# A change to a kernel

A Trainium2 kernel in raw Bass. Each change is traced through the code before it is run; then its result is given, and at the end why.

## The inputs

From the reference program:

~~~python
D_MODEL = 1024
BATCH = 1
SEQ = 256
DEPTH = 2
HEAD_DIM = 64
N_HEADS = D_MODEL // HEAD_DIM
H_DSA = N_HEADS // 2
H_FOX = N_HEADS - H_DSA
D_LATENT = D_MODEL // 8
H_IDX = 8
D_IDX = 64
TOPK_MAX = 256
Q_BLOCK = 128
D_FF = ((8 * D_MODEL // 3 + 127) // 128) * 128
N_BUCKETS = 32
MAX_DISTANCE = 128
EPS = 1e-6
NEG = -1e30
kernel_name = 'hybrid_dsa_fox_macaron'
_drawn_inputs = setup_inputs
def setup_inputs(seed: int = 0) -> dict:
    key = jax.random.key(seed)
    ks = jax.random.split(key, 20)
    in_width = H_DSA * HEAD_DIM + D_LATENT + H_IDX * D_IDX + D_IDX + H_IDX + 3 * H_FOX * HEAD_DIM + H_FOX
    f32 = jnp.float32
    def nrm(k, shape, fan_in):
        return jax.random.normal(k, shape, f32) * (fan_in ** -0.5)
    def gain(k, shape):
        return 1.0 + 0.05 * jax.random.normal(k, shape, f32)
    return {
        'x': jax.random.normal(ks[0], (BATCH, SEQ, D_MODEL), f32),
        'ffn1_norm': gain(ks[1], (DEPTH, D_MODEL)),
        'ffn1_gate': nrm(ks[2], (DEPTH, D_MODEL, D_FF), D_MODEL),
        'ffn1_up': nrm(ks[3], (DEPTH, D_MODEL, D_FF), D_MODEL),
        'ffn1_down': nrm(ks[4], (DEPTH, D_FF, D_MODEL), D_FF),
        'mix_norm': gain(ks[5], (DEPTH, D_MODEL)),
        'w_in': nrm(ks[6], (DEPTH, D_MODEL, in_width), D_MODEL),
        'b_forget': 2.0 + 3.0 * jax.random.uniform(ks[7], (DEPTH, H_FOX), f32),
        'ckv_norm': gain(ks[8], (DEPTH, D_LATENT)),
        'w_uk': nrm(ks[9], (DEPTH, D_LATENT, H_DSA, HEAD_DIM), D_LATENT),
        'w_uv': nrm(ks[10], (DEPTH, D_LATENT, H_DSA, HEAD_DIM), D_LATENT),
        'w_out': nrm(ks[11], (DEPTH, D_MODEL, D_MODEL), D_MODEL),
        'ffn2_norm': gain(ks[12], (DEPTH, D_MODEL)),
        'ffn2_gate': nrm(ks[13], (DEPTH, D_MODEL, D_FF), D_MODEL),
        'ffn2_up': nrm(ks[14], (DEPTH, D_MODEL, D_FF), D_MODEL),
        'ffn2_down': nrm(ks[15], (DEPTH, D_FF, D_MODEL), D_FF),
        'rel_bias': 0.5 * jax.random.normal(ks[16], (N_BUCKETS, H_DSA), f32),
        'final_norm': gain(ks[17], (D_MODEL,)),
    }
def setup_inputs(seed=0):
    import zlib
    import numpy as np
    out = dict(_drawn_inputs(seed))
    spreads = {}
    factors = {}
    for name, (base, spread) in spreads.items():
        noise = np.random.default_rng([zlib.crc32(name.encode()), seed]).standard_normal(out[name].shape)
        drawn = base * np.exp(spread * noise) if base else spread * noise
        out[name] = __import__('jax').numpy.asarray(drawn.astype(out[name].dtype))
    for name, factor in factors.items():
        out[name] = (out[name] * factor).astype(out[name].dtype)
    return out
~~~

## The kernel

This version passes the check below. Parts that the changes do not touch are left out, as marked.

~~~python
from contextlib import ExitStack
import numpy as np
import concourse.bass as bass
from concourse import mybir
F32 = mybir.dt.float32
F32R = mybir.dt.float32r
BF16 = mybir.dt.bfloat16
ALU = mybir.AluOpType
ACT = mybir.ActivationFunctionType
P = 128
D = 1024
S = 256
S3 = 3 * P
DEPTH = 2
NB = S // P
KT = D // P
HD = 64
NH = 8
# ... lines 19 to 21 left out
NBUCKET = 32
# ... lines 23 to 27 left out
SCALE = HD ** -0.5
W_SCALE = NH ** -0.5
UNIT = 1024
FRONT = 2 * UNIT
CHUNK = 3 * UNIT
MIXC = 12
LC = 2 * NF + MIXC
# ... lines 35 to 41 stand in the diff
NEXT = [(MIX_USED[0], MIX_USED[1][0]), ((FRONT, UNIT), FRONT)] * (DEPTH - 1) + [(MIX_USED[0], MIX_USED[1][0]), ((0, 0), 0)]
KI, QI, KA, QA, FX = 0, 1, 5, 9, 13
NFEAT = 21
NQI = KA - QI
NTILE = 1 + NFEAT - QA
# ... lines 47 to 59 stand in the diff
            return ctx.enter_context(nc.sbuf_tensor(name, shape, dt))
        def sems(names):
            return [ctx.enter_context(nc.semaphore(n)) for n in names.split()]
# ... lines 63 to 67 left out
        xhi, xlo = xboth[:, :, 0:S], xboth[:, :, S:2 * S]
        ones = sb("ones", [P, P])
        diag = sb("diag", [P, NB, P])
# ... lines 71 to 78 stand in the diff
        mhalf = sb("mhalf", [P, NB])
        gains_all = sb("gains_all", [P, DEPTH, NG])
        fgain = sb("fgain", [P, D])
# ... lines 82 to 86 left out
        cst = sb("cst", [P, NC])
        nident = sb("nident", [P, P], BF16)
        bias = sb("bias", [P, NH, S])
        feat = sb("feat", [P, NFEAT, S])
        xn = feat[:, NFEAT - 9:NFEAT - 1, :].rearrange("p a t -> p (a t)").rearrange("p (b d) -> p b d", b=NB)
# ... lines 92 to 98 stand in the diff
        mz = sb("mz", [P, NB, NH])
        ez = sb("ez", [P, NB, NH])
        lz = sb("lz", [P, NB, NH])
# ... lines 102 to 105 left out
        chi = sb("chi", [P, S], F32R)
        clo = sb("clo", [P, S], F32R)
        score = sb("score", [P, S3])
        top8 = sb("top8", [P, NB, 8])
        drop = sb("drop", [P, S3], BF16)
        lg = sb("lg", [P, 4, S3])
# ... lines 112 to 115 left out
        pr = sb("pr", [P, 4, S3])
        relu = pr
        prT = sb("prT", [P, 2, S3])
# ... lines 119 to 123 left out
        warm = sb("warm", [P, NB])
        spare = sb("spare", [P, 2 * NB])
        ident = cst[:, C_ID:C_ID + P]
# ... lines 127 to 135 stand in the diff
        ps = ctx.enter_context(nc.psum_tensor("ps", [P, 8, 512], F32))
        GU = 4
        ROWS_FFN, ROWS_MIX = 2, 7
        CB = 2
        KIB = 0
        TABB = 3
        WARMB = 6
        WFB = 3
        SUM, CUMQ = 1, S
        LOGB, TURNB, PVB, FILLB, VALB = 6, 5, 4, 2, 0
        NPAIR = NH
        front_in, back_in = sems("front_in0 front_in1"), sems("back_in0 back_in1")
        lead_in, x_in = sems("lead_in0 lead_in1"), sems("x_in0 x_in1")
        lead_hi, id_in = sems("lead_hi id_in")
        table_in, const_in, rb_in, gain_in, fgain_in = sems("table_in const_in rb_in gain_in fgain_in")
        table_out, bias_in, out_done = sems("table_out bias_in out_done")
        half_set, nident_set, rb_set, tab_mm, tab_sb = sems(
            "half_set nident_set rb_set tab_mm tab_sb")
        hi_front, hi_back = sems("hi_front hi_back")
        w_front, w_back = sems("w_front w_back")
# ... lines 156 to 167 stand in the diff
        wft_out, wf_mm, cn_out, chi_out, clo_out = sems("wft_out wf_mm cn_out chi_out clo_out")
        idx_mm, relu_out, score_out, top_step, drop_out = sems("idx_mm relu_out score_out top_step drop_out")
        va_mm, va_out, vf_mm, vf_out = sems("va_mm va_out vf_mm vf_out")
        qk_mm, lg_out, mt_out, nm_out, pr_out = sems("qk_mm lg_out mt_out nm_out pr_out")
        tr_mm, prT_out, pv_mm = sems("tr_mm prT_out pv_mm")
        rinv_out, prn_out, othi_out, otlo_out = sems("rinv_out prn_out othi_out otlo_out")
        (fin_out,) = sems("fin_out")
# ... lines 175 to 182 left out
        def _(sp):
            sp.dma_start(X[:, 0, :], x[:, 0, :]).then_inc(x_in[0], 16)
            sp.dma_start(X[:, 1, :], x[:, 1, :]).then_inc(x_in[1], 16)
            for g in range(2):
                sp.dma_start(raw[:, 0, g * UNIT:(g + 1) * UNIT], stream[0, :, g * UNIT:(g + 1) * UNIT]).then_inc(lead_in[g], 16)
            def load_front(s, i):
                sp.dma_start(raw[:, s, 0:FRONT], stream[bass.ds(i * 2 + s, 1), :, 0:FRONT].rearrange(
                    "a p n -> (a p) n")).then_inc(front_in[s], 16)
            def load_back(s, i):
                sp.dma_start(raw[:, s, FRONT:CHUNK], stream[bass.ds(i * 2 + s, 1), :, FRONT:CHUNK].rearrange(
                    "a p n -> (a p) n")).then_inc(back_in[s], 16)
            def reload(i):
                for s in range(2):
                    sp.wait_ge(w_front, (i * 2 + s - 1) * 2)
                    load_front(s, i)
                    sp.wait_ge(w_back, i * 2 + s - 1)
                    load_back(s, i)
            load_front(1, 0)
            load_back(0, 0)
# ... lines 202 to 219 stand in the diff
                    at = slice(j * 512, (j + 1) * 512)
                    sp.wait_ge(fin_out, 2 * b + j + 1)
                    sp.dma_start(out[b, :, at], xn[:, b, at]).then_inc(out_done, 16)
            sp.wait_ge(out_done, 16 * NB * 2)
        @block.gpsimd
        def _(pool):
# ... lines 226 to 233 left out
            def share(l, hh):
                n, s = l * 2 * NH + hh + 1, hh % 4
                pool.wait_ge(pr_out, n)
                nc.gpsimd.tensor_tensor(rinv[:, :, hh], rsum[:, :, hh], mone[:, :], ALU.pow).then_inc(rinv_out, 1)
                pool.wait_ge(rinv_out, n)
                for b, at, m in ((0, slice(0, P), P), (1, slice(P, S3), S)):
                    t = nc.gpsimd.tensor_tensor(pr[:, s, at], pr[:, s, at], rinv[:, b, hh:hh + 1].to_broadcast([P, m]),
                                                ALU.mult)
                t.then_inc(prn_out, 1)
            pool.wait_ge(rb_in, 16)
            pool.wait_ge(table_in, 16)
            nc.gpsimd.tensor_copy(rbhi, rb).then_inc(rb_set, 1)
            nc.gpsimd.tensor_copy(onehot_r, onehot).then_inc(rb_set, 1)
            pool.wait_ge(rb_set, 2)
            nc.gpsimd.tensor_tensor(rblo, rb, rbhi.bitcast(F32), ALU.subtract).then_inc(rb_set, 1)
# ... lines 249 to 259 stand in the diff
            power(DEPTH * 3)
        @block.scalar
        def _(act):
            def split_front(l, k, i=0, used=FRONT):
                act.wait_ge(front_in[k % 2], front_arrivals(l, k, i))
                for at in (slice(0, used // 2), slice(used // 2, used)):
                    nc.scalar.copy(whi[:, k % 2, at], raw[:, k % 2, at]).then_inc(hi_front, 1)
            def split_back(l, k, i=0, used=UNIT):
# ... lines 268 to 274 left out
            def norm(n, g, l, first=False):
                squares(n, 0)
                for k in range(KT):
                    if k % 2 == 0:
                        act.wait_ge(xt_mm, n * (KT // 2) + (k // 2 + 1))
                    nc.scalar.mul(xhi[:, k, :], ps[:, 4 + k // 2, S * (k % 2):S * (k % 2) + S],
                                  gains_all[:, l, g + k:g + k + 1]).then_inc(xhi_out, 1)
                if first:
                    act.wait_ge(lead_in[1], 16)
                    nc.scalar.copy(whi[:, 0, UNIT:FRONT], raw[:, 0, UNIT:FRONT]).then_inc(hi_front, 2)
# ... lines 285 to 287 left out
            def ffn(l, phase):
                k0 = phase * (NF + MIXC)
                def step(f, i=0, back=UNIT, front=FRONT):
                    s, n = f % 2, l * (2 * NF) + i * 2 + (phase * NF + f)
# ... lines 292 to 306 left out
                    if front:
                        act.wait_ge(front_done, n + 1)
                        split_front(l, k0 + f + 2, i, front)
# ... lines 310 to 320 stand in the diff
            def mix(l):
                def front(m):
                    split_front(l, NF + m, used=MIX_USED[m][0] if m < MIXC else FRONT)
                def back(m):
                    split_back(l, NF + m, used=MIX_USED[m][1] if m < MIXC else UNIT)
                def probs(hh):
                    act.wait_ge(nm_out, l * 2 * NH + hh + 1)
                    t = hh % 4
                    if hh >= 4:
                        act.wait_ge(tr_mm, l * 2 * NH + hh - 3)
                    nc.scalar.activation(pr[:, t, 0:P], lg[:, t, 0:P], ACT.Exp, bias=nm[:, t, 0:1],
                                         scale=SCALE, accum_out=rsum[:, 0, hh:hh + 1])
                    nc.scalar.activation(pr[:, t, P:S3], lg[:, t, P:S3], ACT.Exp, bias=nm[:, t, 1:2],
                                         scale=SCALE, accum_out=rsum[:, 1, hh:hh + 1]).then_inc(pr_out, 1)
                def out_high(p):
                    act.wait_ge(pv_mm, l * NPAIR + p + 1)
                    nc.scalar.copy(ohi[:, p, :], ps[:, PVB, 0:S]).then_inc(othi_out, 1)
# ... lines 338 to 343 stand in the diff
                query_out(QI)
                act.wait_ge(az_out, l + 1)
                nc.scalar.activation(ez[:], az[:], ACT.Exp, scale=-1.0).then_inc(ez_out, 1)
                act.wait_ge(ez_out, l + 1)
                nc.scalar.activation(lz[:], ez[:], ACT.Ln, bias=1.0).then_inc(lz_out, 1)
                act.wait_ge(c_mm, l + 1)
                front(2)
                act.wait_ge(feat_mm, l * NFEAT + (KI + 1))
# ... lines 352 to 360 stand in the diff
                front(3)
                query_out(QI + 3)
                def relu_head(h):
# ... lines 364 to 366 left out
                    nc.scalar.activation(relu[:, h % 4, :], ps[:, (6, 2)[h // 2 % 2] + h % 2, 0:S3], ACT.Relu,
                                         scale=SCALE * W_SCALE).then_inc(relu_out, 1)
# ... lines 369 to 375 left out
                relu_head(2)
                relu_head(3)
                key_out(KA + 2)
# ... lines 379 to 384 stand in the diff
                back(3)
                front(4)
                act.wait_ge(feat_mm, l * NFEAT + (QA + 1))
# ... lines 388 to 396 left out
                for p in range(NPAIR + 2):
# ... lines 398 to 414 left out
                    if p == 4:
                        act.wait_ge(vf_mm, l * 2 * 4 + 2 * 4)
                        for b in range(NB):
                            nc.scalar.mul(val[:, b, D // 2:D], ps[:, VALB + b, :], rstd[:, b:b + 1]).then_inc(vf_out, 1)
# ... lines 419 to 428 left out
                    if p == 8:
                        act.wait_ge(wo_mm, l * 2 * KT + 10)
                        front(12)
                        act.wait_ge(wo_mm, l * 2 * KT + 12)
# ... lines 433 to 441 stand in the diff
            act.wait_ge(gain_in, 16)
            for l in range(DEPTH):
                norm(l * 3, G_FFN1, l, first=l == 0)
# ... lines 445 to 454 left out
        def _(pe):
# ... lines 456 to 473 left out
            def lead(n):
                for g in range(2):
# ... lines 476 to 479 left out
                    for k in range(KT):
                        if g == 0:
                            pe.wait_ge(xhi_out, n + k + 1)
                        nc.tensor.matmul(ps[:, g, 0:S], whi[:, 0, g * UNIT + k * P:g * UNIT + (k + 1) * P], xhi[:, k, :],
                                         start=k == 0, stop=False)
                    pe.wait_ge(w_front, g + 1)
                    for k in range(KT):
                        nc.tensor.matmul(ps[:, g, 0:S], wlo[:, 0, g * UNIT + k * P:g * UNIT + (k + 1) * P], xhi[:, k, :],
                                         start=False, stop=False)
                for k in range(KT):
                    pe.wait_ge(xlo_out, n + k + 1)
                    last = [nc.tensor.matmul(ps[:, g, 0:S], whi[:, 0, g * UNIT + k * P:g * UNIT + (k + 1) * P], xlo[:, k, :],
                                             start=False, stop=k == KT - 1) for g in range(2)]
                return last
            def relative_bias():
                pe.wait_ge(rb_set, 3)
                nc.tensor.matmul(ps[0:NH, TABB, 0:TAB], rbhi, onehot_r, start=True, stop=False)
                nc.tensor.matmul(ps[0:NH, TABB, 0:TAB], rblo, onehot_r, start=False, stop=True).then_inc(tab_mm, 1)
            def w(s, at, n):
                return whi[:, s, at:at + n], wlo[:, s, at:at + n]
            def xt(k, b=None):
                at = slice(0, S) if b is None else slice(b * P, (b + 1) * P)
# ... lines 502 to 522 left out
            def ffn(l, phase):
                k0 = phase * (NF + MIXC)
                def up(f, i=0):
                    s, n = f % 2, l * (2 * NF) + i * 2 + (phase * NF + f)
                    if f == 0:
                        if (l, phase) == (0, 0):
# ... lines 529 to 534 left out
                        gate, up = first([(ps[:, g, 0:S], lambda k, g=g: w(0, g * UNIT + k * P, P)) for g in range(2)],
                                         l * (3 * KT) + 2 * phase * KT)
# ... lines 537 to 539 left out
                    for g in range(2):
                        if f >= 3:
                            if g == 0:
                                pe.wait_ge(gsum_out, l * (2 * NF - 2) + i * 2 + (phase * (NF - 1) + f - 2))
                            else:
                                pe.wait_ge(usum_out, l * (2 * NF - 4) + i * 2 + (phase * (NF - 2) + f - 2))
                        front_here(l, k0 + f, i, g)
                        for k in range(KT):
                            if f == 1 and g == 0 and k == KT // 2:
                                spread_rows(l * 3 + 2 * phase, ROWS_FFN)
                            if f == NF - 1 and g == 1:
                                t = three(ps[:, GU + 2 * s + 1, 0:S], w(s, UNIT + k * P, P), xt(k), k == 0, k == KT - 1)
                            else:
                                t = wide(GU + 2 * s + g, w(s, g * UNIT + k * P, P), k)
                        t.then_inc((gate_mm, front_done)[g], 1)
                def down(f, i=0):
                    s, n = f % 2, l * (2 * NF) + i * 2 + (phase * NF + f)
# ... lines 557 to 567 left out
                if (l, phase) == (0, 0):
                    pe.wait_ge(tab_sb, 1)
                down(0)
                with pe.Fori(0, NF // 2 - 2) as i:
# ... lines 572 to 580 left out
            def mix(l):
# ... lines 582 to 604 left out
                def project(k, b, s, at):
                    a = ohi[:, k, b * P:(b + 1) * P], olo[:, k, b * P:(b + 1) * P]
                    for j in range(2):
                        t = three(ps[:, 2 * b + j, :], a, w(s, at + j * 512, 512), k == 0, k == KT - 1)
                        if (k, b, j) == (KT - 1, 1, 0):
                            t.then_inc(acc_mm, 1)
                    t.then_inc(wo_mm, 1)
                def logits(p):
                    g, h2 = divmod(p, NH // 2)
                    q, key = (QA + h2, KA + h2) if g == 0 else (FX + 2 * h2, FX + 2 * h2 + 1)
                    if p:
                        pe.wait_ge(lg_out, l * 2 * NH + 2 * p)
                    if g:
                        pe.wait_ge(feat_out, l * NTILE + (7 + 2 * h2))
# ... lines 619 to 634 stand in the diff
                        pe.wait_ge(prT_out, l * 2 * NH + hh)
                    for j in range(3):
                        t = nc.tensor.transpose(ps[:, TURNB, j * P:(j + 1) * P], pr[:, hh % 4, j * P:(j + 1) * P], ident)
                    t.then_inc(tr_mm, 1)
                def attend(p):
# ... lines 640 to 644 left out
                    for i in range(2):
                        v = slice((2 * p + i) * HD, (2 * p + i + 1) * HD)
                        nc.tensor.matmul(ps[i * HD:(i + 1) * HD, PVB, 0:S], val[:, 0, v], prT[:, i, 0:S],
                                         start=True, stop=False)
                    for i in range(2):
                        v = slice((2 * p + i) * HD, (2 * p + i + 1) * HD)
                        t = nc.tensor.matmul(ps[i * HD:(i + 1) * HD, PVB, P:S], val[:, 1, v], prT[:, i, S:S3],
                                             start=False, stop=True)
                    t.then_inc(pv_mm, 1)
                def token_major():
                    pe.wait_ge(wft_out, l + 1)
                    for b in range(NB):
                        t = nc.tensor.matmul(ps[:, WFB, b * 2 * NH:(b + 1) * 2 * NH], wft[:, b * P:(b + 1) * P],
# ... lines 658 to 668 left out
                t, u = first([(ps[:, CB, 0:S], lambda k: w(0, k * P, P)),
                              (ps[0:KW, KIB, 0:S], lambda k: w(0, KT * P + k * KW, KW))], l * (3 * KT) + KT)
# ... lines 671 to 673 left out
                tile(QI + 1, front(1), UNIT, token_major)
                tile(QI + 2, back(1), FRONT, latent_rows)
                pe.wait_ge(logf_out, l + 1)
                for b in range(NB):
                    nc.tensor.matmul(ps[0:NH, SUM, 0:S], logf[:, b, :], tri[:, b, :], start=b == 0, stop=b == 1)
                for b in range(NB):
                    for r in range(b + 1):
                        t = nc.tensor.matmul(ps[:, SUM, CUMQ + b * NH:CUMQ + (b + 1) * NH], tri[:, r, b * P:(b + 1) * P],
                                             logf[:, r, :], start=r == 0, stop=r == b)
                t.then_inc(cum_mm, 1)
                s = front(2)
                tile(QI + 3, s, 0)
                def index(h2, bank):
                    pe.wait_ge(qi_out, l * NQI + (h2 + 1))
                    if h2 >= 2:
                        pe.wait_ge(relu_out, l * NH + 2 * (h2 - 1))
                    for i in range(2):
                        rows = slice(HD * i, HD * i + HD)
                        nc.tensor.matmul(ps[:, bank + i, 0:P], feat[rows, QI + h2, 0:P], feat[rows, KI, 0:P],
                                         start=True, stop=True)
                    for i in range(2):
                        rows = slice(HD * i, HD * i + HD)
                        nc.tensor.matmul(ps[:, bank + i, P:S3], feat[rows, QI + h2, P:S], feat[rows, KI, :],
# ... lines 697 to 699 left out
                pe.wait_ge(z_out, l + 1)
                def key(j):
# ... lines 702 to 705 left out
                    three(ps[:, GU + j % 2, 0:S], w(s, UNIT + (j - KA) * P, P), (chi[:, :], clo[:, :]),
                          True, True).then_inc(feat_mm, 1)
                index(0, 6)
                index(1, 2)
                pe.wait_ge(clo_out, l + 1)
                key(KA)
                key(KA + 1)
                pe.wait_ge(cum_out, l + 1)
                for b in range(NB):
                    t = three(ps[:, b, :], (chi[:, b * P:(b + 1) * P], clo[:, b * P:(b + 1) * P]),
                              w(s, UNIT + 512, 512), True, True)
                t.then_inc(va_mm, 1)
                index(2, 6)
                key(KA + 2)
# ... lines 720 to 724 left out
                tile(QA + 2, front(3), UNIT)
# ... lines 726 to 728 left out
                tile(FX + 1, front(4), UNIT)
# ... lines 730 to 738 left out
                tile(FX + 4, front(5), UNIT, bank=FILLB)
# ... lines 740 to 743 left out
                tile(FX + 7, front(6), UNIT, bank=FILLB)
# ... lines 745 to 751 left out
                value(1, 0, s, UNIT)
# ... lines 753 to 755 left out
                value(1, 1, s, UNIT)
                back(7)
                value(2, 0, s, FRONT)
# ... lines 759 to 765 stand in the diff
                value(3, 0, s, 0)
                turn(6)
                value(3, 1, s, 0)
# ... lines 769 to 774 left out
                project(0, 0, s, 0)
                project(0, 1, s, 0)
                turn(8)
                pe.wait_ge(otlo_out, l * NPAIR + 2)
                project(1, 0, s, UNIT)
# ... lines 780 to 782 left out
                project(1, 1, s, UNIT)
                back(9)
                pe.wait_ge(otlo_out, l * NPAIR + 3)
                project(2, 0, s, FRONT)
                turn(10)
                project(2, 1, s, FRONT)
# ... lines 789 to 793 left out
                project(3, 0, s, 0)
                project(3, 1, s, 0)
                turn(12)
# ... lines 797 to 804 stand in the diff
                turn(14)
                project(5, 1, s, FRONT)
                turn(15)
                s = front(11)
                pe.wait_ge(otlo_out, l * NPAIR + 7)
                project(6, 0, s, 0)
                attend(7)
                project(6, 1, s, 0)
                back(11)
# ... lines 814 to 822 stand in the diff
                norm(l * 3)
                ffn(l, 0)
                norm(l * 3 + 1)
# ... lines 826 to 829 left out
        def _(dve):
            def split_front(l, k, i=0, used=FRONT, halves=(0, 1)):
                for half in halves:
                    s, at = k % 2, slice(half * (used // 2), (half + 1) * (used // 2))
                    dve.wait_ge(hi_front, chunk(l, k, i) * 2 + (half + 1))
                    nc.vector.tensor_tensor(wlo[:, s, at], raw[:, s, at], whi[:, s, at].bitcast(F32),
                                            ALU.subtract).then_inc(w_front, 1)
            def split_back(l, k, i=0, used=UNIT):
                s, at = k % 2, slice(FRONT, FRONT + used)
                dve.wait_ge(hi_back, chunk(l, k, i) + 1)
                nc.vector.tensor_tensor(wlo[:, s, at], raw[:, s, at], whi[:, s, at].bitcast(F32),
                                        ALU.subtract).then_inc(w_back, 1)
# ... lines 842 to 844 left out
            def mean(n, b):
                dve.wait_ge(ss_out, n * NB + b + 1)
                nc.vector.tensor_scalar(ms[:, b:b + 1], ss[:, b:b + 1], 1.0 / D, EPS, ALU.mult, ALU.add
                                        ).then_inc(ms_out, 1)
            def norm(n, g, l, k, bank, first=False):
                if first:
                    dve.wait_ge(lead_in[0], 16)
                    nc.vector.tensor_copy(whi[:, 0, 0:UNIT], raw[:, 0, 0:UNIT]).then_inc(lead_hi, 1)
                    dve.wait_ge(lead_hi, 1)
                    nc.vector.tensor_tensor(wlo[:, 0, 0:UNIT], raw[:, 0, 0:UNIT], whi[:, 0, 0:UNIT].bitcast(F32),
                                            ALU.subtract).then_inc(w_front, 1)
                for t in range(KT):
                    if t % 2 == 0:
                        dve.wait_ge(xhi_out, n * KT + (t + 2))
                    nc.vector.scalar_tensor_tensor(
                        out=xlo[:, t, :], in0=ps[:, 4 + t // 2, S * (t % 2):S * (t % 2) + S],
                        scalar=gains_all[:, l, g + t:g + t + 1], in1=xhi[:, t, :].bitcast(F32),
                        op0=ALU.mult, op1=ALU.subtract).then_inc(xlo_out, 1)
# ... lines 863 to 870 left out
                for b in range(NB):
                    dve.wait_ge(rstd_out, n * NB + b + 1)
                    t = nc.vector.tensor_scalar(diag[:, b, :], ident, rstd[:, b:b + 1], None, ALU.mult)
# ... lines 874 to 880 left out
            def residual(b, j, factor):
                at = slice(j * 512, (j + 1) * 512)
                nc.vector.scalar_tensor_tensor(out=X[:, b, at], in0=ps[:, 2 * b + j, :], scalar=factor,
                                               in1=X[:, b, at], op0=ALU.mult, op1=ALU.add).then_inc(x_ready, 1)
            def ffn(l, phase):
                k0 = phase * (NF + MIXC)
                def step(f, i=0, back=UNIT, front=FRONT):
                    s, n = f % 2, l * (2 * NF) + i * 2 + (phase * NF + f)
                    dve.wait_ge(gate_mm, n + 1)
                    if f == 0:
                        nc.vector.tensor_tensor(hg[:, s, :], ps[:, 0, 0:S], rows[:, :], ALU.mult).then_inc(hg_out, 1)
                    else:
                        m, bank = l * (2 * NF - 2) + i * 2 + (phase * (NF - 1) + f), GU + 2 * s
                        dve.wait_ge(glo_out, m)
                        nc.vector.tensor_tensor(gsum[:, s, :], ps[:, bank, 0:S], glo[:, s, :], ALU.add).then_inc(gsum_out, 1)
                        dve.wait_ge(gsum_out, m)
                        nc.vector.tensor_tensor(hg[:, s, :], gsum[:, s, :], rows[:, :], ALU.mult).then_inc(hg_out, 1)
                    dve.wait_ge(hg_out, n + 1)
                    nc.vector.tensor_tensor(ur[:, s, :], hg[:, s, :], rows[:, :], ALU.mult).then_inc(ur_out, 1)
                    dve.wait_ge(sig_out, n + 1)
                    dve.wait_ge(ur_out, n + 1)
                    nc.vector.tensor_tensor(ht[:, s, :], ur[:, s, :], sig[:, s, :], ALU.mult).then_inc(ht_out, 1)
# ... lines 903 to 905 left out
                    else:
                        u = l * (2 * NF - 4) + i * 2 + (phase * (NF - 2) + f)
                        dve.wait_ge(ulo_out, u)
                        nc.vector.tensor_tensor(usum[:, s, :], ps[:, bank + 1, 0:S], ulo[:, s, :], ALU.add
# ... lines 910 to 912 left out
                    dve.wait_ge(ht_out, n + 1)
                    nc.vector.tensor_tensor(hf[:, s, :], ht[:, s, :], up, ALU.mult).then_inc(h_out, 1)
                    dve.wait_ge(hhi_out, n + 1)
                    nc.vector.tensor_tensor(hlo[:, s, :], hf[:, s, :], hhi[:, s, :].bitcast(F32), ALU.subtract
# ... lines 917 to 923 left out
                with dve.Fori(0, NF // 2 - 2) as i:
                    step(2, i)
                    step(3, i)
                (front, back), after = NEXT[l * 2 + phase]
                step(NF - 2, front=front)
                step(NF - 1, back=back, front=0)
                dve.wait_ge(acc_mm, l * 5 + (3 * phase + 1))
                residual(0, 0, 0.5)
                residual(0, 1, 0.5)
                dve.wait_ge(acc_mm, l * 5 + (3 * phase + 2))
                residual(1, 0, 0.5)
                dve.wait_ge(back_done, l * (2 * NF) + (phase + 1) * NF)
                residual(1, 1, 0.5)
            def mix(l):
                def front(m, halves=(0, 1)):
                    split_front(l, NF + m, used=MIX_USED[m][0] if m < MIXC else FRONT, halves=halves)
                def back(m):
                    split_back(l, NF + m, used=MIX_USED[m][1] if m < MIXC else UNIT)
                def take(r0, r1):
                    ats = slice(0, P), slice(P, S3)
# ... lines 944 to 952 left out
                            wait_apart(top_step, n + (b + 1), NB + b)
                            nc.vector.match_replace(score[:, ats[b]], top8[:, b, :], score[:, ats[b]], TAKEN
                                                    ).then_inc(top_step, 1)
# ... lines 956 to 964 stand in the diff
                    dve.wait_ge(lg_out, l * 2 * NH + (hh + 1))
                    if g == 0:
                        nc.vector.tensor_scalar(nm[:, s, :], mx[:, s, :], -SCALE, None, ALU.mult).then_inc(nm_out, 1)
                    else:
                        nc.vector.scalar_tensor_tensor(out=mt[:, s, :], in0=mx[:, s, :], scalar=SCALE,
                                                       in1=cumq[:, :, h], op0=ALU.mult, op1=ALU.add).then_inc(mt_out, 1)
                        dve.wait_ge(mt_out, l * NH + (h + 1))
                        nc.vector.tensor_tensor(nm[:, s, :], cumq[:, :, h], mt[:, s, :], ALU.subtract).then_inc(nm_out, 1)
                def turned(hh):
                    dve.wait_ge(tr_mm, l * 2 * NH + (hh + 1))
                    nc.vector.tensor_copy(prT[:, hh % 2, :], ps[:, TURNB, 0:S3]).then_inc(prT_out, 1)
                def out_low(p):
                    dve.wait_ge(othi_out, l * NPAIR + (p + 1))
                    nc.vector.tensor_tensor(olo[:, p, :], ps[:, PVB, 0:S], ohi[:, p, :].bitcast(F32), ALU.subtract
                                            ).then_inc(otlo_out, 1)
                def tile_out(j, bank=GU):
                    dve.wait_ge(feat_mm, l * NFEAT + j + 1)
                    nc.vector.tensor_tensor(feat[:, j, :], ps[:, bank + j % 2, 0:S], rows[:, :], ALU.mult
                                            ).then_inc(feat_out, 1)
                dve.wait_ge(const_in, 16)
# ... lines 985 to 991 stand in the diff
                back(1)
                dve.wait_ge(wf_mm, l + 1)
                for b in range(NB):
                    at = b * 2 * NH
                    nc.vector.tensor_scalar(wf[:, b, :], ps[:, WFB, at:at + NH], rstd[:, b:b + 1],
                                            rstd[:, b:b + 1], ALU.mult, ALU.mult)
                    t = nc.vector.scalar_tensor_tensor(out=zf[:, b, :], in0=ps[:, WFB, at + NH:at + 2 * NH],
                                                       scalar=rstd[:, b:b + 1], in1=gains_all[:, l, G_BF:G_BF + NH],
                                                       op0=ALU.mult, op1=ALU.add)
                t.then_inc(z_out, 1)
                dve.wait_ge(z_out, l + 1)
                nc.vector.tensor_scalar(mz[:], zf[:], 0.0, None, ALU.min)
                nc.vector.scalar_tensor_tensor(out=az[:], in0=zf[:], scalar=-1.0, in1=zf[:], op0=ALU.mult,
                                               op1=ALU.max).then_inc(az_out, 1)
                dve.wait_ge(css_mm, l + 1)
                nc.vector.tensor_scalar(cms[:, :], ps[:, CB, 0:NB], 1.0 / P, EPS, ALU.mult, ALU.add).then_inc(cms_out, 1)
                dve.wait_ge(crstd_out, l + 1)
                for b in range(NB):
                    t = nc.vector.tensor_scalar(diag[:, b, :], ident, crstd[:, b:b + 1], None, ALU.mult)
                t.then_inc(cdiag_out, 1)
                dve.wait_ge(lz_out, l + 1)
                nc.vector.tensor_tensor(logf[:], mz[:], lz[:], ALU.subtract).then_inc(logf_out, 1)
                dve.wait_ge(crows_mm, l + 1)
                nc.vector.tensor_tensor(cn, ct, ps[:, CB, 0:S], ALU.mult).then_inc(cn_out, 1)
# ... lines 1016 to 1028 stand in the diff
                nc.vector.scalar_tensor_tensor(out=clo[:], in0=cn, scalar=gains_all[:, l, G_CKV:G_CKV + 1],
                                               in1=chi[:].bitcast(F32), op0=ALU.mult, op1=ALU.subtract
                                               ).then_inc(clo_out, 1)
                front(3)
                for h in range(NH):
# ... lines 1034 to 1036 left out
                    for b, at, n in ((0, slice(0, P), P), (1, slice(P, S3), S)):
                        t = nc.vector.scalar_tensor_tensor(
                            out=score[:, at], in0=relu[:, h % 4, at], scalar=wf[:, b, h:h + 1],
                            in1=score[:, at] if h else cmask[:, S - n:S], op0=ALU.mult, op1=ALU.add)
# ... lines 1041 to 1070 left out
                dve.wait_ge(bias_in, 16)
# ... lines 1072 to 1112 left out
                residual(0, 1, 1.0)
                dve.wait_ge(acc_mm, l * 5 + 3)
                residual(1, 0, 1.0)
# ... lines 1116 to 1122 stand in the diff
                dve.wait_ge(x_in[b], 16)
                nc.vector.memset(spare[:, b:b + 1], 0.0).then_inc(x_ready, 2)
            for l in range(DEPTH):
# ... lines 1126 to 1131 left out
            def close(b, j):
                at = slice(j * 512, (j + 1) * 512)
                nc.vector.scalar_tensor_tensor(out=xn[:, b, at], in0=X[:, b, at], scalar=rstd[:, b:b + 1],
                                               in1=fgain[:, at], op0=ALU.mult, op1=ALU.mult).then_inc(fin_out, 1)
            mean(DEPTH * 3, 0)
            dve.wait_ge(fgain_in, 16)
# ... lines 1138 to 1144 left out
def bucket(dist):
    dist, exact = max(dist, 0), NBUCKET // 2
    if dist < exact:
        return dist
    ratio = MAXDIST // exact
# ... lines 1150 to 1164 stand in the diff
def by_k(w, n):
    layers, k, cols = w.shape
    return w.reshape(layers, k // P, P, cols // n, n).transpose(0, 3, 2, 1, 4).reshape(layers, cols // n, P, -1)
def lay_out(a):
    f = np.float32
    stream = np.zeros((DEPTH, LC, P, CHUNK), f)
    for name, at in (("ffn1", 0), ("ffn2", NF + MIXC)):
        stream[:, at:at + NF, :, 0:UNIT] = by_k(a[name + "_gate"], P)
        stream[:, at:at + NF, :, UNIT:FRONT] = by_k(a[name + "_up"], P)
        stream[:, at:at + NF, :, FRONT:] = a[name + "_down"].reshape(DEPTH, NF, P, D)
    w = a["w_in"]
    hw = NH * HD
    at = np.cumsum([0, hw, P, NH * HD, HD, NH, hw, hw, hw, NH])
# ... lines 1178 to 1181 left out
    place = {
        0: [np.concatenate([by_k(c, P)[:, 0], by_k(np.concatenate([ki, wi, fl], 2), KW)[:, 0]], 2)],
        1: [qi[:, 0], qi[:, 1], qi[:, 2]],
        2: [qi[:, 3], np.concatenate([a["w_uk"].reshape(DEPTH, P, hw), a["w_uv"].reshape(DEPTH, P, hw)], 2), qa[:, 0]],
# ... lines 1186 to 1189 left out
        7: [fv[:, :, i * UNIT:(i + 1) * UNIT] for i in range(3)],
        8: [fv[:, :, 3 * UNIT:]],
# ... lines 1192 to 1195 left out
    for m, parts in place.items():
        for i, part in enumerate(parts):
            if part is not None:
                stream[:, NF + m, :, i * UNIT:i * UNIT + part.shape[2]] = part
    gains = np.zeros((P, DEPTH, NG), f)
# ... lines 1201 to 1204 left out
    return {
        "x": np.ascontiguousarray(a["x"].reshape(NB, P, D).transpose(1, 0, 2)),
        "stream": stream.reshape(NCHUNK, P, CHUNK),
        "gains": gains,
        "final_gain": np.ascontiguousarray(np.broadcast_to(a["final_norm"][None], (P, D))),
        "consts": shape_constants(),
        "rel_bias": np.ascontiguousarray(a["rel_bias"]),
    }
def kernel(**inputs):
    import concourse.bacc as bacc
    from concourse.bass_utils import run_bass_kernel_spmd
    arrays = lay_out({k: np.asarray(v) for k, v in inputs.items()})
# ... lines 1217 to 1219 left out
    table = nc.dram_tensor("table", (NH, P * TAB), F32, kind="Internal").ap()
    trunk(nc, *args, out, table)
    r = run_bass_kernel_spmd(nc, [arrays], core_ids=[0])
    return r.results[0]["out"].reshape(1, S, D)
~~~

## The check

Each version is built for the chip and then run in the instruction-level simulator with its race detector on. The run must end, and the outputs must be finite and agree with the reference within bounds. A version can fail by a data race, a semaphore race, a deadlock, NaN or inf, wrong values, a read of memory that it has not written, or a refusal by the build. The simulator fills memory that was never written with NaN and refuses most reads of bytes that still belong to an earlier tile.

## Change 1, to the kernel above

~~~diff
--- before.py
+++ after.py
@@ -35,7 +35,6 @@
 NCHUNK = DEPTH * LC
 TAB = 384
 TINY = 8
-LO = 64
 KW = HD + 2 * NH
 MIX_USED = [(KT * (P + KW), TINY), (FRONT, UNIT), (FRONT, UNIT), (FRONT, UNIT), (FRONT, UNIT), (FRONT, UNIT),
             (FRONT, TINY), (FRONT, UNIT), (UNIT, TINY), (FRONT, UNIT), (FRONT, UNIT), (UNIT, UNIT)]
@@ -47,13 +46,11 @@
 G_FFN1, G_MIX, G_FFN2, G_CKV, G_BF = 0, KT, 2 * KT, 3 * KT, 3 * KT + 1
 NG = G_BF + NH
 C_ID = 0
-C_OH = C_ID + P
-C_RB = C_OH + TAB
-C_CM = C_RB + NH
+C_CM = C_ID + P
 C_NC = C_CM + S
 C_U = C_NC + S3
-C_E = C_U + NB * S
-NC = C_E + NH * P
+NC = C_U + NB * S
+C_OH = NC
 def trunk(nc, x, stream, gains, final_gain, consts, rel_bias, out, table):
     with ExitStack() as ctx:
         def sb(name, shape, dt=F32):
@@ -71,8 +68,7 @@
         rows = sb("rows", [P, S])
         ur = sb("ur", [P, 2, S])
         ht = sb("ht", [P, 2, S])
-        pickr = sb("pickr", [LO + NH, NH, P], F32R)
-        nc2 = sb("nc2", [LO + NH, S3], F32R)
+        decay = sb("decay", [P, NH, S3])
         ss = sb("ss", [P, NB])
         ms = sb("ms", [P, NB])
         rstd = sb("rstd", [P, NB])
@@ -92,7 +88,8 @@
         val = sb("val", [P, NB, D])
         gsum, usum, glo, ulo = (val[:, i // 2, i % 2 * 512:i % 2 * 512 + 512].rearrange("p (a t) -> p a t", a=2)
                                 for i in range(4))
-        wft = sb("wft", [2 * NH, S])
+        wft = decay[0:2 * NH, 1, 0:S]
+        ncum = decay[0:NH, 2, 0:S]
         wf = sb("wf", [P, NB, NH])
         zf = sb("zf", [P, NB, NH])
         az = sb("az", [P, NB, NH])
@@ -127,9 +124,8 @@
         cmask = cst[:, C_CM:C_CM + S]
         noncausal = cst[:, C_NC:C_NC + S3]
         tri = cst[:, C_U:C_U + NB * S].rearrange("p (b t) -> p b t", b=NB)
-        pick = cst[0:LO + NH, C_E:C_E + NH * P].rearrange("p (h q) -> p h q", h=NH)
-        onehot = cst[0:NBUCKET, C_OH:C_OH + TAB]
-        rb = cst[0:NBUCKET, C_RB:C_RB + NH]
+        onehot = decay[0:NBUCKET, 0, :]
+        rb = decay[0:NBUCKET, 1, 0:NH]
         onehot_r = ohi[0:NBUCKET, 0:2, :].rearrange("p a t -> p (a t)")[:, 0:TAB]
         rbhi, rblo = (olo[0:NBUCKET, 0, i * NH:(i + 1) * NH] for i in range(2))
         tab = prT[0:NH, 0, :]
@@ -156,12 +152,13 @@
         front_done, back_done = sems("front_done back_done")
         x_ready, ss_out, ms_out, rstd_out, diag_out, rows_mm, rows_out = sems(
             "x_ready ss_out ms_out rstd_out diag_out rows_mm rows_out")
-        ones_set, nc2_set, pickr_set, ur_out, ht_out, nchi_out = sems("ones_set nc2_set pickr_set ur_out ht_out nchi_out")
+        ones_set, zero_set, ur_out, ht_out = sems("ones_set zero_set ur_out ht_out")
         xt_mm, xhi_out, xlo_out = sems("xt_mm xhi_out xlo_out")
         gate_mm, glo_out, gsum_out, ulo_out, usum_out = sems("gate_mm glo_out gsum_out ulo_out usum_out")
         sig_out, hg_out, h_out, hhi_out, hlo_out, acc_mm = sems("sig_out hg_out h_out hhi_out hlo_out acc_mm")
         feat_mm, feat_out, ka_out, qi_out, wo_mm = sems("feat_mm feat_out ka_out qi_out wo_mm")
-        ncum_out, nclo_out, z_out, az_out, ez_out, lz_out, logf_out = sems("ncum_out nclo_out z_out az_out ez_out lz_out logf_out")
+        ncum_out, ncum_in, decay_in, decay_set = sems("ncum_out ncum_in decay_in decay_set")
+        z_out, az_out, ez_out, lz_out, logf_out = sems("z_out az_out ez_out lz_out logf_out")
         cum_mm, cum_out = sems("cum_mm cum_out")
         c_mm, ct_out, csq_out, css_mm, cms_out, crstd_out, cdiag_out, crows_mm = sems(
             "c_mm ct_out csq_out css_mm cms_out crstd_out cdiag_out crows_mm")
@@ -202,18 +199,7 @@
             load_back(1, 0)
             sp.dma_start(cst[:, C_CM:NC], consts[:, C_CM:NC]).then_inc(const_in, 16)
             reload(1)
-            sp.wait_ge(tab_sb, 1)
-            sp.dma_start(table[:, 0:TAB], tab).then_inc(table_out, 16)
-            reload(2)
-            sp.wait_ge(table_out, 16)
-            sp.dma_start(table[:, TAB:P * TAB].rearrange("h (p y) -> h p y", y=TAB),
-                         table[:, 0:TAB].unsqueeze(1).to_broadcast([NH, P - 1, TAB])).then_inc(table_out, 16)
-            reload(3)
-            sp.wait_ge(table_out, 32)
-            skew = table[:, P - 1:P - 1 + P * (TAB - 1)].rearrange("h (p y) -> p h y", y=TAB - 1)
-            sp.dma_start(bias[:, :, :], skew[:, :, 0:S]).then_inc(bias_in, 16)
-            sp.dma_start(fgain[:, :], final_gain).then_inc(fgain_in, 16)
-            with sp.Fori(4, NCHUNK // 2) as i:
+            with sp.Fori(2, NCHUNK // 2) as i:
                 reload(i)
             for b in range(NB):
                 for j in range(2):
@@ -249,11 +235,14 @@
             for l in range(DEPTH):
                 power(l * 3)
                 power(l * 3 + 1)
-                if l == 0:
-                    pool.wait_ge(const_in, 16)
-                    nc.gpsimd.tensor_copy(pickr[:], pick).then_inc(pickr_set, 1)
                 pool.wait_ge(cms_out, l + 1)
                 nc.gpsimd.tensor_tensor(crstd[:, :], cms[:, :], mhalf[:, :], ALU.pow).then_inc(crstd_out, 1)
+                pool.wait_ge(decay_in, (l + 1) * 32)
+                pool.wait_ge(const_in, 16)
+                for at in (slice(0, P), slice(S, S3)):
+                    t = nc.gpsimd.tensor_tensor(decay[:, :, at], decay[:, :, at],
+                                                cmask[:, P:S].unsqueeze(1).to_broadcast([P, NH, P]), ALU.add)
+                t.then_inc(decay_set, 1)
                 for hh in range(2 * NH):
                     share(l, hh)
                 power(l * 3 + 2)
@@ -310,11 +299,17 @@
                 if (l, phase) == (0, 0):
                     act.wait_ge(tab_mm, 1)
                     nc.scalar.mul(tab, ps[0:NH, TABB, 0:TAB], 1.0 / SCALE).then_inc(tab_sb, 1)
+                    act.wait_ge(tab_sb, 1)
+                    act.dma_start(table[:, 0:TAB], tab).then_inc(table_out, 16)
                 step(0)
                 step(1)
                 with act.Fori(0, NF // 2 - 2) as i:
                     step(2, i)
                     step(3, i)
+                if (l, phase) == (0, 0):
+                    act.wait_ge(table_out, 16)
+                    act.dma_start(table[:, TAB:P * TAB].rearrange("h (p y) -> h p y", y=TAB),
+                                  table[:, 0:TAB].unsqueeze(1).to_broadcast([NH, P - 1, TAB])).then_inc(table_out, 16)
                 (front, back), after = NEXT[l * 2 + phase]
                 step(NF - 2, front=front)
                 step(NF - 1, back=back, front=after)
@@ -338,6 +333,11 @@
                 def query_out(j):
                     act.wait_ge(feat_mm, l * NFEAT + j + 1)
                     nc.scalar.copy(feat[:, j, :], ps[:, GU + j % 2, 0:S]).then_inc(qi_out, 1)
+                if l == 0:
+                    act.wait_ge(table_out, 32)
+                    skew = table[:, P - 1:P - 1 + P * (TAB - 1)].rearrange("h (p y) -> p h y", y=TAB - 1)
+                    act.dma_start(bias[:, :, :], skew[:, :, 0:S]).then_inc(bias_in, 16)
+                    act.dma_start(fgain[:, :], final_gain).then_inc(fgain_in, 16)
                 back(1)
                 act.wait_ge(ct_out, l + 1)
                 nc.scalar.activation(csq, ct, ACT.Square).then_inc(csq_out, 1)
@@ -352,9 +352,10 @@
                 back(2)
                 query_out(QI + 1)
                 act.wait_ge(cum_mm, l + 1)
-                for at, n in ((0, P), (P, S)):
-                    t = nc.scalar.mul(nc2[0:NH, at:at + n], ps[0:NH, SUM, 0:n], -1.0 / SCALE)
-                t.then_inc(nchi_out, 1)
+                nc.scalar.mul(ncum, ps[0:NH, SUM, 0:S], -1.0 / SCALE).then_inc(ncum_out, 1)
+                act.wait_ge(ncum_out, l + 1)
+                act.wait_ge(bias_in, 16)
+                act.dma_start(table[:, 0:S], ncum).then_inc(ncum_in, 16)
                 act.wait_ge(cn_out, l + 1)
                 nc.scalar.mul(chi[:, :], cn, gains_all[:, l, G_CKV:G_CKV + 1]).then_inc(chi_out, 1)
                 query_out(QI + 2)
@@ -379,6 +380,10 @@
                 key_out(KA + 3)
                 for h in range(4, NH):
                     relu_head(h)
+                act.wait_ge(ncum_in, (l + 1) * 16)
+                for at, n in ((0, P), (P, S)):
+                    act.dma_start(decay[:, :, at:at + n], table[:, 0:n].unsqueeze(0).to_broadcast([P, NH, n])
+                                  ).then_inc(decay_in, 16)
                 act.wait_ge(va_mm, l + 1)
                 for b in range(NB):
                     nc.scalar.copy(val[:, b, 0:D // 2], ps[:, b, :]).then_inc(va_out, 1)
@@ -433,9 +438,9 @@
                         back(12)
                 act.wait_ge(wo_mm, l * 2 * KT + 14)
                 front(13)
-            act.dma_start(cst[:, 0:C_OH], consts[:, 0:C_OH]).then_inc(id_in, 16)
+            act.dma_start(cst[:, 0:C_CM], consts[:, 0:C_CM]).then_inc(id_in, 16)
             act.dma_start(gains_all[:, :, :], gains).then_inc(gain_in, 16)
-            act.dma_start(onehot, consts[0:NBUCKET, C_OH:C_RB]).then_inc(table_in, 16)
+            act.dma_start(onehot, consts[0:NBUCKET, C_OH:C_OH + TAB]).then_inc(table_in, 16)
             act.dma_start(rb, rel_bias).then_inc(rb_in, 16)
             act.wait_ge(half_set, 1)
             nc.scalar.activation(warm[:], mhalf[:, 0:NB], ACT.Sigmoid)
@@ -619,16 +624,14 @@
                     for i in range(2):
                         if g == 0:
                             nc.tensor.matmul(ps[:, LOGB + i, 0:S3], nident[:], drop[:], start=True, stop=True)
-                        else:
-                            nc.tensor.matmul(ps[:, LOGB + i, 0:S3], pickr[:, 2 * h2 + i, :], nc2[:, :], start=True, stop=True)
                     for i in range(2):
                         rows = slice(HD * i, HD * i + HD)
                         nc.tensor.matmul(ps[:, LOGB + i, 0:P], feat[rows, q, 0:P], feat[rows, key, 0:P],
-                                         start=False, stop=True, skip_group_check=True)
+                                         start=g == 1, stop=True, skip_group_check=True)
                     for i in range(2):
                         rows = slice(HD * i, HD * i + HD)
                         nc.tensor.matmul(ps[:, LOGB + i, P:S3], feat[rows, q, P:S], feat[rows, key, :],
-                                         start=False, stop=True, skip_group_check=True).then_inc(qk_mm, 1)
+                                         start=g == 1, stop=True, skip_group_check=True).then_inc(qk_mm, 1)
                 def turn(hh):
                     pe.wait_ge(prn_out, l * 2 * NH + (hh + 1))
                     if hh:
@@ -759,7 +762,6 @@
                 turn(4)
                 value(2, 1, s, FRONT)
                 turn(5)
-                pe.wait_ge(pickr_set, 1)
                 logits(4)
                 attend(2)
                 s = front(8)
@@ -797,8 +799,8 @@
                 pe.wait_ge(otlo_out, l * NPAIR + 5)
                 project(4, 0, s, UNIT)
                 turn(13)
+                project(4, 1, s, UNIT)
                 attend(6)
-                project(4, 1, s, UNIT)
                 back(10)
                 pe.wait_ge(otlo_out, l * NPAIR + 6)
                 project(5, 0, s, FRONT)
@@ -814,9 +816,9 @@
                 pe.wait_ge(otlo_out, l * NPAIR + 8)
                 project(7, 0, s, FRONT)
                 project(7, 1, s, FRONT)
-            pe.wait_ge(nc2_set, 1)
-            for i in range(10):
-                nc.tensor.matmul(ps[:, WARMB, 0:S3], nc2[:, 0:P], nc2[:, :], start=True, stop=True)
+            pe.wait_ge(zero_set, 1)
+            for i in range(14):
+                nc.tensor.matmul(ps[:, WARMB, 0:S], chi[:, 0:P], chi[:, :], start=True, stop=True)
             pe.wait_ge(id_in, 16)
             pe.wait_ge(ones_set, 1)
             for l in range(DEPTH):
@@ -956,9 +958,11 @@
                 def maxima(hh):
                     g, h = divmod(hh, NH)
                     s, bank = hh % 4, LOGB + hh % 2
+                    if hh == NH:
+                        dve.wait_ge(decay_set, l + 1)
                     wait_apart(qk_mm, l * 2 * NH + (hh + 1))
                     for b, at, n in ((0, slice(0, P), P), (1, slice(P, S3), S)):
-                        add = (bias[:, h, S - n:S] if g == 0 else cmask[:, S - n:S])
+                        add = bias[:, h, S - n:S] if g == 0 else decay[:, h, at]
                         t = nc.vector.tensor_tensor_reduce(lg[:, s, at], ps[:, bank, at], add, 1.0, LOWEST,
                                                            ALU.add, ALU.max, mx[:, s, b:b + 1])
                     t.then_inc(lg_out, 1)
@@ -985,7 +989,7 @@
                 dve.wait_ge(c_mm, l + 1)
                 nc.vector.tensor_tensor(ct, ps[:, CB, 0:S], rows[:, :], ALU.mult).then_inc(ct_out, 1)
                 dve.wait_ge(feat_mm, l * NFEAT + KI + 1)
-                nc.vector.tensor_copy(wft[:, :], ps[HD:KW, KIB, 0:S]).then_inc(wft_out, 1)
+                nc.vector.tensor_copy(wft, ps[HD:KW, KIB, 0:S]).then_inc(wft_out, 1)
                 for half in (slice(0, HD), slice(HD, P)):
                     t = nc.vector.tensor_tensor(feat[half, KI, :], ps[0:HD, KIB, 0:S], rows[0:HD, :], ALU.mult)
                 t.then_inc(feat_out, 1)
@@ -1016,13 +1020,7 @@
                 front(2, (0,))
                 front(2, (1,))
                 back(2)
-                dve.wait_ge(nc2_set, 1)
-                dve.wait_ge(nchi_out, l + 1)
-                for at, n in ((0, P), (P, S)):
-                    t = nc.vector.scalar_tensor_tensor(
-                        out=nc2[LO:LO + NH, at:at + n], in0=ps[0:NH, SUM, 0:n], scalar=-1.0 / SCALE,
-                        in1=nc2[0:NH, at:at + n].bitcast(F32), op0=ALU.mult, op1=ALU.subtract)
-                t.then_inc(nclo_out, 1)
+                dve.wait_ge(ncum_out, l + 1)
                 nc.vector.tensor_copy(cumq[:].rearrange("p b h -> p (b h)"),
                                       ps[:, SUM, CUMQ:CUMQ + NB * NH]).then_inc(cum_out, 1)
                 dve.wait_ge(chi_out, l + 1)
@@ -1116,7 +1114,7 @@
                 dve.wait_ge(wo_mm, l * 2 * KT + 2 * KT)
                 residual(1, 1, 1.0)
             nc.vector.memset(ones[:], 1.0).then_inc(ones_set, 1)
-            nc.vector.memset(nc2[:].bitcast(F32), 0.0).then_inc(nc2_set, 1)
+            nc.vector.memset(chi[:].bitcast(F32), 0.0).then_inc(zero_set, 1)
             dve.wait_ge(id_in, 16)
             nc.vector.tensor_scalar(nident[:], ident, NEG, None, ALU.mult).then_inc(nident_set, 1)
             for b in range(NB):
@@ -1150,15 +1148,13 @@
     steps = sum(dist ** exact >= exact ** exact * ratio ** k for k in range(1, exact + 1))
     return min(exact + steps, NBUCKET - 1)
 def shape_constants():
-    c = np.zeros((P, NC), np.float32)
+    c = np.zeros((P, NC + TAB), np.float32)
     row, col = np.arange(P)[:, None], np.arange(P)[None, :]
     c[:, C_ID:C_ID + P] = row == col
     c[:, C_CM + P:C_CM + S] = np.where(col > row, np.float32(NEG), np.float32(0))
     c[:, C_NC:C_NC + P] = c[:, C_NC + 2 * P:C_NC + S3] = col > row
     for b in range(NB):
         c[:, C_U + b * S:C_U + (b + 1) * S] = b * P + row <= np.arange(S)[None, :]
-    for h in range(NH):
-        c[[h, LO + h], C_E + h * P:C_E + (h + 1) * P] = 1
     for y in range(TAB):
         c[bucket(2 * P - 1 - y), C_OH + y] = 1
     return c
~~~

### Trace

1. Hunks in order.
- Constants: `LO` goes. `C_CM = C_ID + P`, `NC = C_U + NB*S`, `C_OH = NC`; the rb and E columns leave `cst`.
- SBUF: `pickr` and `nc2` go, and `decay` [P, 8, 384] F32 arrives. `wft`, `ncum`, `onehot` and `rb` become views of it.
- Semaphores: `nc2_set pickr_set nchi_out nclo_out` go. `zero_set ncum_in decay_in decay_set` arrive.
- SP: table, bias and fgain DMAs leave; the loop starts at 2.
- Pool: the pickr copy goes, and a mask add into `decay` with `decay_set` arrives.
- ACT: table DMAs in ffn(0,0), bias/fgain DMAs at mix(0), an `ncum` store to `table`, and two broadcast loads into `decay`.
- PE: no seed matmul for g == 1, where `start=g == 1`. `attend(6)` follows `project(4, 1)`. The warm-up uses `chi`, 14 times.
- DVE: `maxima` adds `decay[:, h, at]`, the low-half nc2 write goes, and the memset is on `chi`.
- Host: consts is NC + TAB wide.

2. Space. Removed bytes per partition: pickr 4096, nc2 1536, wft 1024, and cst (384+8+1024)*4 = 5664, in all 12320. Added: 8*384*4 = 12288. The total falls by 32 bytes, so the allocation still fits. Four semaphores leave and four arrive.

3. Constants. `cst[:, 0:C_CM]` loads columns 0..127 and `cst[:, C_CM:NC]` loads the rest of cst. `onehot` comes from `consts[0:NBUCKET, C_OH:C_OH + TAB]`, columns NC..NC+383, which the host fills and the array is wide enough to hold. `rb` still comes from `rel_bias`, [32, 8] into `decay[0:32, 1, 0:8]`. Every column of the views has a writer.

4. Does anything overwrite `onehot` or `rb` before Pool has read them? The first overwriter is DVE's `wft` copy, `decay[0:16, 1, 0:256]`, after `feat_mm` for KI. Pool's third `rb_set` follows both copies; PE waits `rb_set, 3`, runs the table matmuls, and much later raises that `feat_mm`. The chain Pool → PE → DVE covers it. The ACT loads into `decay` come later still.

5. Table chain. ACT writes `tab`, waits `tab_sb, 1`, and stores with `table_out` to 16. After the loop it waits 16 and replicates rows, reaching 32. mix(0) waits 32 and then reads the skew. Last element: 127 + 128*383 - 1 = 49150, inside 49152. Each dependent DMA has the full completion wait that the Trainium skill's DMA page asks for. Could `tab` in `prT` be overwritten while the store runs? The first visible prT writer is `turned`, after probs on ACT, which follows ACT's `table_out, 32`. Aliases in left-out lines cannot be checked.

6. Can the `ncum` store destroy the bias table early? `act.wait_ge(bias_in, 16)` stands before `act.dma_start(table[:, 0:S], ncum)`, and `ncum_out, l + 1` guards its source. In layer 1 the same DRAM bytes were read by layer 0's decay loads. Pool waited `decay_in` 32, raised `decay_set`; DVE's maxima(8) waited it and led to `nm_out`, which ACT's probs awaited. The read is finished before the second store.

7. `decay` in layer 0. ACT writes `ncum` at `[0:8, 2, 0:256]`, disjoint from wft at index 1. The broadcast loads overwrite both. For ncum, `act.wait_ge(ncum_in, (l + 1) * 16)` orders the source read. For wft, PE's token_major matmuls precede the index matmuls in PE order, and the Trainium skill's TensorE page says matmuls complete in program order; ACT has consumed index heads 4..7 by then. The DVE write of wft precedes that PE read through `wft_out`. All clear.

8. `decay` in layer 1. DVE's wft copy meets layer 0's Pool and DMA writes, ordered by `decay_set`, and its own maxima reads, covered by DVE's own wait on `lg_out` after each maxima. ACT's ncum write meets DVE's layer 0 reads of head 2: all sixteen `nm_out` waits of layer 0 precede it. The loads then meet all eight heads' reads under the same waits. Counts: `decay_in` 32 then 64, `ncum_in` 16 then 32, with no layer 1 increment able to precede layer 0's wait.

9. Are values preserved? Columns 0:128 are block 0, keys 0..127, and get `table[:, 0:128]`. Columns 128:384 are block 1, keys 0..255, and get `table[:, 0:256]`. The triangular part lies at 0:128 and 256:384, exactly Pool's two slices, with `cmask[:, P:S]`. The middle 128 columns need no mask. The term is -cum/SCALE, multiplied by SCALE in the Exp, the same sum that nc2 supplied as hi plus lo. The `mt` and `nm` arithmetic keeps its meaning.

10. Pool add: SBUF F32 operands only, in place with identical patterns. The increment sits on the second of two; each core takes its share in order, and both instructions use each core's own partitions. `const_in` is waited. DVE waits `decay_set` at hh == 8, and the ACT loads precede every probs, so Pool standing at `decay_in` before `share(l, 0)` closes no cycle.

11. PSUM for g == 1. Bank 6+i receives 0:P with start, then P:S3 with start. The second clears has_written bits over the bank but leaves data, per the Trainium skill's PSUM page, and nothing accumulates on 0:P afterwards. Each bank sees one row group, rows 64i. `lg_out, l*16 + 2p` still protects the previous read.

12. The SUM bank: ACT reads it, `ncum_out` follows, and only then does DVE copy `cumq`. PE rewrites bank 1 after `cum_out`. ACT and DVE reads stay apart, as bank collision rules need. The dropped `nclo_out` ordering guarded only nc2, now gone.

13. Warm-up: DVE zeroes all of `chi` [P, 256], and PE waits `zero_set`, reading 0:128 and 0:256. ACT's first real `chi` write follows `cn_out`, far behind those matmuls. F32R written through a bitcast memset is the form nc2 had.

14. The moved attend. `project(4, 1)` raises wo_mm to 10 before pv_mm 7. It needs only otlo 5, already met, and writes banks 2 and 3 rather than PVB 4. `attend(6)` still precedes `turn(14)`, so prT slot 0 is not reused early. ACT's wait for wo_mm 10 is met sooner, never later.

15. SP: `reload(1)` followed by trips 2..NCHUNK/2 - 1 covers the removed reload(2) and reload(3). Their thresholds use i*2+s-1 unchanged. The removed SP waits guarded table work that ACT now waits for itself.

16. Weighing: no fault follows from the printed lines. The riskiest access is the broadcast load over `decay`, which holds the store's source and the wft rows; `act.wait_ge(ncum_in, (l + 1) * 16)` with the earlier index waits closes it. Residual doubt lies in left-out aliases. The forecast is a pass.

Verdict before the run: it passes the check (chance of passing: 87 in 100).

### Result

The version passed the check. It also gave the right result on a Trainium2 chip.

## Why change 1 passed

A near version failed with a data race:

~~~text
PsumBankConflict: PSUM bank conflict (core 0): Activation READ(ps) and the earlier DVE READ(ps) both use PSUM bank 1, partitions 0-31, and nothing orders them: the earlier instruction is DVE instruction #278 and engine Activation is only synchronized with DVE instructions through #273.
Prior Instruction I-4959 : DVE TensorCopy wait:S[cum_mm]>=1 out=[dt.float32@cumq_set:[[16, 128], [1, 16]]] in=[dt.float32@ps_set+768:[[4096, 128], [1, 16]]]  update:S[cum_out]++1
Current Instruction I-512 : ACT Activation wait:S[cum_mm]>=1 out=[dt.float32@decay_set+768:[[3072, 8], [1, 256]]] in=[dt.float32@ps_set+512:[[4096, 8], [1, 256]], 0, -8, 0] func=ActivationFunctionType.Identity  update:S[ncum_out]++1
~~~

From that version to this one:

~~~diff
--- before.py
+++ after.py
@@ -715,5 +715,4 @@
                 key(KA + 1)
                 pe.wait_ge(cum_out, l + 1)
-                pe.wait_ge(ncum_out, l + 1)
                 for b in range(NB):
                     t = three(ps[:, b, :], (chi[:, b * P:(b + 1) * P], clo[:, b * P:(b + 1) * P]),
@@ -1022,5 +1021,5 @@
                 front(2, (1,))
                 back(2)
-                dve.wait_ge(cum_mm, l + 1)
+                dve.wait_ge(ncum_out, l + 1)
                 nc.vector.tensor_copy(cumq[:].rearrange("p b h -> p (b h)"),
                                       ps[:, SUM, CUMQ:CUMQ + NB * NH]).then_inc(cum_out, 1)
~~~

The easiest place to break is PSUM bank 1, `SUM`. After `cum_mm`, ACT reads `ps[0:NH, SUM, 0:S]` into `ncum`, and DVE reads `ps[:, SUM, CUMQ:CUMQ + NB * NH]` into `cumq`. The columns are disjoint, but the bank and partitions 0-31 are shared. The Trainium skill's PSUM page counts read against read on one bank and quadrant as a collision, and the message applies the same rule.

In the near version both readers waited only for `cum_mm`. The message names exactly that pair: I-4959, the DVE TensorCopy at `ps_set+768`, and I-512, the Activation at `ps_set+512`, each with `wait:S[cum_mm]>=1`. ACT was synchronized with DVE only through #273, while the copy is #278.

Here `dve.wait_ge(ncum_out, l + 1)` makes the copy follow the completed ACT read. PE's `pe.wait_ge(cum_out, l + 1)` then covers both readers before `three(ps[:, b, :], ...)` rewrites bank 1 at b = 1, so its separate `ncum_out` wait could go. In the kernel before the change, `dve.wait_ge(nchi_out, l + 1)` stood before DVE's reads of that bank and gave the same protection.

The trace in hindsight. Step 12 decided it: `ncum_out` follows the ACT read, "and only then does DVE copy `cumq`", and PE rewrites bank 1 after `cum_out`. It does not quote the DVE wait, but the order it states is right.

The recounts agree: 12320 bytes removed against 12288 added, last skew element 49150, and `wo_mm` 10 after `project(4, 1)`.

Step 7's claim about index heads and step 8's use of every `nm_out` wait rest partly on left-out lines. Step 12's remark on `nclo_out` is loose: the change deletes that semaphore, and no line it removes waits for it, so the increment ordered nothing, and the conclusion that nothing needed was lost still holds. Step 5's doubt about aliases of `tab` showed no fault in the simulator, and the chip gave the right result.

To carry over. When a change alters which semaphore separates two engines' reads of one PSUM bank and quadrant, check that one read still waits for the other's completion, even if both only read disjoint columns, and that the next PE write there waits for the later of the two.
